# A change to a kernel

A Trainium2 kernel in raw Bass. Each change is traced through the code before it is run; then its result is given, and at the end why.

## The inputs

From the reference program:

~~~python
D_MODEL = 1024
BATCH = 1
SEQ = 256
DEPTH = 1
GRID_W = 64
CTX_LEN = 256
RMS_EPS = 1e-6
SHORT_CONV = 3
D_HYENA = 512
HYENA_ORDER = 2
HYENA_EMB_BANDS = 16
HYENA_EMB_DIM = 1 + 2 * HYENA_EMB_BANDS
HYENA_FILTER_HIDDEN = 64
HYENA_DECAY_TARGET = 1e-2
HYENA_MIN_DECAY = math.log(HYENA_DECAY_TARGET) / 1.5
HYENA_MAX_DECAY = math.log(HYENA_DECAY_TARGET) / 0.3
MLSTM_HEADS = 4
MLSTM_HEAD_DIM = 128
D_MLSTM = MLSTM_HEADS * MLSTM_HEAD_DIM
MLSTM_CHUNK = 128
N_BRANCHES = 2
HY_COLS = (HYENA_ORDER + 1) * D_HYENA
ML_COLS = 4 * D_MLSTM
GATE_COLS = 4 * MLSTM_HEADS
MERGE_COLS = N_BRANCHES * D_MODEL
ML_START = HY_COLS
GATE_START = ML_START + ML_COLS
MERGE_START = GATE_START + GATE_COLS
D_IN_PROJ = MERGE_START + MERGE_COLS
N_EXPERTS = 16
EC_CAPACITY_FACTOR = 2
D_FF_EXPERT = 2 * D_MODEL
DEPTH_2 = 2
HEAD_DIM = 64
ATTN_GROUPS = ((128, 1), (512, 4), (2048, 16))
N_GROUPS = len(ATTN_GROUPS)
HEADS_PER_GROUP = 6
N_ATTN_HEADS = N_GROUPS * HEADS_PER_GROUP
def setup_inputs(seed=0):
    out = dict(first_inputs(seed))
    for name, value in second_inputs(seed + 1).items():
        if name != "x":
            out[name + "_2"] = value
    return out
def setup_inputs(seed=0):
    import zlib
    import numpy as np
    out = dict(_drawn_inputs(seed))
    spreads = {}
    factors = {'b_ada': 3.164,
     'norm_mix_g': 8.0,
     'norm_ffn_g': 38.953,
     'hy_f_b1': 8.0,
     'hy_f_w2': 2.803,
     'hy_f_b2': 7.081,
     'hy_f_w3': 2.897,
     'ml_norm_g': 64.0,
     'rel_bias_2': 8.0,
     'b_in_2': 8.0,
     'ctx': 8.0,
     'c_ctx': 8.0,
     'b_in': 4.856,
     'ml_conv': 8.0,
     'w_branch_ml': 2.889,
     'final_norm_g': 2.704}
    for name, (base, spread) in spreads.items():
        noise = np.random.default_rng([zlib.crc32(name.encode()), seed]).standard_normal(out[name].shape)
        drawn = base * np.exp(spread * noise) if base else spread * noise
        out[name] = __import__('jax').numpy.asarray(drawn.astype(out[name].dtype))
    for name, factor in factors.items():
        out[name] = (out[name] * factor).astype(out[name].dtype)
    return out
~~~

## The kernel

This version passes the check below. Parts that the changes do not touch are left out, as marked.

~~~python
from contextlib import ExitStack
import numpy as np
import concourse.bass as bass
from concourse import mybir
F32 = mybir.dt.float32
F32R = mybir.dt.float32r
ACT = mybir.ActivationFunctionType
ALU = mybir.AluOpType
AX = mybir.AxisListType
P = 128
T = 256
D = 1024
KD = D // P
# ... lines 14 to 24 left out
ML0, GATE0, MERGE0 = 1536, 3584, 3600
# ... lines 26 to 39 left out
C_ADA, C_NMIX, C_NFFN, C_BIN, C_BMERGE = 0, 48, 56, 64, 92
D_HYC, D_MLC, D_MLG, D_C, D_CC, D_HSKIP = 0, 36, 60, 64, 72, 80
# ... lines 42 to 47 left out
        self.first, self.engine, self.count, self.per = {}, [], [], {"A": 0, "V": 0}
    def add(self, name, n, engines="V"):
        self.first[name] = len(self.engine)
        for i in range(n):
            e = engines[i % len(engines)]
            self.per[e] += 1
            self.engine.append(e)
            self.count.append(self.per[e])
# ... lines 56 to 59 left out
        self.count[u] = self.count[v] - 1
    def at(self, name, i=0):
        return self.first[name] + i
# ... lines 63 to 107 left out
def plan_units():
    u = Units()
    u.add("packs", 2)
# ... lines 111 to 156 stand in the diff
    u.add("h2T", 4, "AV")
    u.add("route", 1)
    u.add("bc5", 2, "AV")
# ... lines 160 to 163 left out
def kernel_program(nc, a, k, out):
    U = plan_units()
    with ExitStack() as ctx:
        def sb(name, cols, rows=P):
# ... lines 168 to 170 left out
        bank = [ctx.enter_context(nc.psum_tensor(f"bank{i}", [P, 512], F32)) for i in range(8)]
# ... lines 172 to 185 left out
        ident = sb("ident", P)
        colA = sb("colA", P)
# ... lines 188 to 191 left out
        def region(off, *dims):
            n = int(np.prod(dims))
            v = arena[:, off:off + n]
            if len(dims) == 2:
                return v.rearrange("p (a b) -> p a b", a=dims[0])
            if len(dims) == 3:
                return v.rearrange("p (a b c) -> p a b c", a=dims[0], b=dims[1])
            if len(dims) == 4:
                return v.rearrange("p (a b c d) -> p a b c d", a=dims[0], b=dims[1], c=dims[2])
            return v
# ... lines 202 to 205 left out
        hT3 = hT[:].rearrange("p (k t) -> p k t", k=KD)
        ones = sb("ones", P)
        filtK = region(0, 2, 2, 2, 512)
        filt = region(4096, 2, 2, 2, 512)
        gates = region(4096, 16, T)
        adarow = region(8192, 4, 512)
        zhy = region(8192, 12, T)
        win = region(10240, 2, 2, 512)
        w3 = region(17424, 2048)
        qT = region(11264, 4, T)
# ... lines 216 to 220 left out
        hcT = region(17424, KD, T)
        kw = region(17424, 2, 2, 512)
# ... lines 223 to 229 stand in the diff
        dft = region(24616, 2, 2, T)
# ... lines 231 to 235 left out
        sTad = region(27688, 8, 32)
        YB = region(27688, 4, T)
# ... lines 238 to 247 stand in the diff
        sel = region(6144, 2, CAP)
# ... lines 249 to 297 left out
        adacol = sb("adacol", 96)
        adaT = adacol[:].rearrange("p (j s) -> p j s", s=2)
# ... lines 300 to 307 left out
        selsum = sb("selsum", 2)
# ... lines 309 to 353 left out
        landed = [sem(f"slot{i}_landed") for i in range(RING)]
        expert_landed = [sem(f"expert{i}_landed") for i in range(XRING)]
        half_landed = [sem(f"half{i}_landed") for i in range(RING)]
        def w_cols(w, c0, width):
            v = w.rearrange("(k p) c -> p k c", p=P)[:, :, c0:c0 + width]
            h = v.shape[1] // 2
            return [((0, h * width), v[:, 0:h]), ((h * width, (v.shape[1] - h) * width), v[:, h:])]
        def w_rows(w, r0, nk):
            v = w[r0:r0 + nk * P].rearrange("(k p) c -> p k c", p=P)
            h = (nk + 1) // 2
# ... lines 364 to 389 stand in the diff
        PER_EXPERT = 12
# ... lines 391 to 400 left out
        def add_half(key, src, unit, part=False):
# ... lines 402 to 451 left out
        def slot(n, *dims):
            o = (n % RING) * SLOT
            v = ring[:, o:o + int(np.prod(dims))]
            return v.rearrange("p (k c) -> p k c", k=dims[0])
        def arrived(eng, n):
            eng.wait_ge(landed[n % RING], 32 * (n // RING + 1))
        freed = {"A": s["freed_act"], "V": s["freed_dve"]}
        def wait_emptied(eng, name, n=None):
            last = {}
            i0 = U.first[name]
            total = n
            if total is None:
                later = [f for f in U.first.values() if f > i0]
                total = (min(later) if later else len(U.engine)) - i0
            for u in range(i0, i0 + total):
                last[U.engine[u]] = U.count[u]
            for e, v in last.items():
                eng.wait_ge(freed[e], v)
        block = ctx.enter_context(nc.Block())
        @block.sync
        def _(sp):
            def load(n, parts):
                for (off, size), src in parts:
                    o = (n % RING) * SLOT + off
                    dst = ring[:, o:o + size]
                    if len(src.shape) == 3:
                        dst = dst.rearrange("p (k c) -> p k c", k=src.shape[1])
                    sp.dma_start(dst, src).then_inc(landed[n % RING], 16)
            for dst, src in first_loads:
                sp.dma_start(dst, src).then_inc(s["packs_landed"], 16)
            for dst, src in filter_loads:
                sp.dma_start(dst, src).then_inc(s["filt_landed"], 16)
            for dst, src in window_loads:
                sp.dma_start(dst, src).then_inc(s["x_landed"], 16)
            for n, (parts, last) in enumerate(slots):
                if n >= RING:
                    sp.wait_ge(s["unit_done"], slots[n - RING][1] + 1)
                load(n, parts)
            def expert_load(e, c, place=None):
                place = c if place is None else place
                n = 2 if c < 8 else 4
# ... lines 493 to 499 stand in the diff
            expert_load(0, 3)
            sp.wait_ge(s["merged_ready"], 4)
            expert_load(0, 4)
            sp.wait_ge(s["unit_done"], U.at("out1", 1) + 1)
            expert_load(0, 5)
            sp.wait_ge(s["unit_done"], U.at("out1", 3) + 1)
            expert_load(0, 6)
            wait_emptied(sp, "out1")
            expert_load(0, 7)
            with sp.Fori(0, EXPERTS - 2, 2) as e:
                for c in range(XRING, XRING + 2 * PER_EXPERT):
                    sp.wait_ge(s["slots_used"], e * PER_EXPERT + (c - XRING + 1))
# ... lines 512 to 579 left out
        def _(act):
            A = nc.scalar
            chain = [0]
            def link(ins):
                chain[0] += 1
                ins.then_inc(s["act_step"], 1)
                act.wait_ge(s["act_step"], chain[0])
            def take(name, i=0):
                u = U.at(name, i)
                assert U.engine[u] == "A", name
                act.wait_ge(s["unit_done"], u + 1)
                return bank[u % 8]
            def give(ins):
                ins.then_inc(s["freed_act"], 1)
            def root(k, dst, src):
                act.wait_ge(s["var_ready"], k)
                A.activation(dst, src, ACT.Sqrt).then_inc(s["sqrt_ready"], 1)
            for dst, src in table_loads:
                act.dma_start(dst, src).then_inc(s["tables_landed"], 16)
# ... lines 599 to 601 left out
            A.activation(sTad[:, :, 1], colB[:, D_CC:D_CC + 8], ACT.Silu).then_inc(s["silu_c"], 1)
            act.wait_ge(s["filt_landed"], 16 * len(filter_loads))
            act.wait_ge(s["sin_arg1"], 1)
# ... lines 605 to 618 stand in the diff
                if U.engine[U.at("filtK", i)] == "A":
# ... lines 620 to 634 left out
            def raw(name, n, tile0, k):
                for i in range(n):
                    b = take(name, i)
                    if k + i >= 4:
                        act.wait_ge(s["conv_done"], k + i - 3)
                    for j in range(2):
                        c = C_BIN + tile0 + 2 * i + j
                        ins = A.activation(praw[:, (k + i) % 4, j], b[:, j * T:(j + 1) * T], ACT.Identity,
                                           bias=colA[:, c:c + 1])
                    ins.then_inc(s["freed_act"], 1)
            def silu_conv(k, dst):
                act.wait_ge(s["conv_done"], k + 1)
# ... lines 647 to 677 stand in the diff
            for i in range(2):
                b = take("o", i)
                for j in range(2):
# ... lines 681 to 690 stand in the diff
                        act.wait_ge(s["freed_dve"], U.count[U.at(f"num{h - 1}.{t}")])
                    for d in range(2):
                        c = 16 + (d * 2 + t) * 4 + h
# ... lines 694 to 720 stand in the diff
            A.activation(affn.rearrange("p t e -> p (t e)"), affn.rearrange("p t e -> p (t e)"), ACT.Exp).then_inc(s["aff_exp"], 1)
            give(A.copy(bc5[:, 0:512], take("bc5", 0)[:]))
            def expert(e):
# ... lines 724 to 726 left out
                A.copy(ysb, bank[0][:, 0:T]).then_inc(s["y_evac"], 1)
# ... lines 728 to 750 left out
            def norm_root(t):
                nroot[0] += 1
                act.wait_ge(s["var_ready"], nroot[0])
                A.activation(sm[:, 8 + t:9 + t], sm[:, 25 + 2 * t:26 + 2 * t], ACT.Sqrt,
                             bias=cst[:, 2:3]).then_inc(s["sqrt_ready"], 1)
# ... lines 756 to 825 left out
        def _(dve):
            V = nc.vector
            chain = [0]
            def link(ins):
                chain[0] += 1
                ins.then_inc(s["dve_step"], 1)
                dve.wait_ge(s["dve_step"], chain[0])
            def take(name, i=0):
                u = U.at(name, i)
                assert U.engine[u] == "V", name
                dve.wait_ge(s["unit_done"], u + 1)
                return bank[u % 8]
            def give(ins):
                ins.then_inc(s["freed_dve"], 1)
            def tt(o, i0, i1, op=ALU.mult):
                return V.tensor_tensor(o, i0, i1, op)
# ... lines 842 to 848 left out
            V.tensor_copy(colA[:, 0:108], b[:, 0:108]).then_inc(s["freed_dve"], 1)
# ... lines 850 to 867 left out
            dve.sem_inc(s["freed_dve"], 1)
# ... lines 869 to 871 left out
            dve.sem_inc(s["freed_dve"], 1)
# ... lines 873 to 885 left out
            dve.wait_ge(s["freed_dve"], U.count[U.at("filt", 7)])
            for o in range(2):
                link(tt(filt[0:1, 0, o, 0], filt[0:1, 0, o, 0], skipb[:, o * 512:(o + 1) * 512], ALU.add))
            for t in range(2):
                for o in range(2):
                    link(tt(Utmp[:, 0], filt[:, t, o, 0], filt[:, t, o, 1], ALU.subtract))
# ... lines 892 to 905 stand in the diff
            link(tt(sm[:, 4:8], mv[:, :, 0], mv[:, :, 0]))
            link(tt(sm[:, 4:8], sm[:, 4:8], mv[:, :, 1], ALU.add))
# ... lines 908 to 919 stand in the diff
            for t in range(2):
                ins = V.tensor_scalar(xn[:, t], x3[:, t], sm[:, 12 + t:13 + t], None, ALU.mult)
            ins.then_inc(s["x_norm"], 1)
            for i in range(8):
                if U.engine[U.at("filtK", i)] == "V":
                    b = take("filtK", i)
                    o, f, q = i // 4, (i // 2) % 2, i % 2
                    give(V.tensor_scalar(filtK[:, o, q, f], b[:], dftw[:, f:f + 1], None, ALU.mult))
            ada_columns(0)
# ... lines 929 to 935 stand in the diff
# ... lines 936 to 942 left out
            dve.wait_ge(s["unit_done"], U.at("hx", 3) + 1)
# ... lines 944 to 947 left out
            def conv(k, dst, wc, stride, rows, last_unit):
                dve.wait_ge(s["freed_act"], U.count[last_unit])
                src = praw[:, k % 4]
                L = T // rows
                for j in range(2):
                    link(V.tensor_scalar(dst[:, j], src[:, j], colB[:, wc + stride + j:wc + stride + j + 1], None, ALU.mult))
                for j in range(2):
                    y = dst[:, j].rearrange("p (r l) -> p r l", r=rows)
                    v = src[:, j].rearrange("p (r l) -> p r l", r=rows)
                    link(stt(y[:, :, 1:L], v[:, :, 0:L - 1], colB[:, wc + j:wc + j + 1], y[:, :, 1:L], ALU.mult, ALU.add))
                for j in range(2):
                    y = dst[:, j].rearrange("p (r l) -> p r l", r=rows)
                    v = src[:, j].rearrange("p (r l) -> p r l", r=rows)
                    c = wc + 2 * stride + j
                    ins = stt(y[:, :, 0:L - 1], v[:, :, 1:L], colB[:, c:c + 1], y[:, :, 0:L - 1], ALU.mult, ALU.add)
                    if j == 0:
                        link(ins)
                ins.then_inc(s["conv_done"], 1)
            b = take("reltab")
            give(tt(relbuf, b[0:AH, 0:384], distmask, ALU.add))
            dve.wait_ge(s["freed_dve"], U.count[U.at("reltab")])
            dve.sem_inc(s["rel_ready"], 1)
            conv(0, kT[:, 0:2], D_MLC + 4, 8, 4, U.at("kx", 0))
            conv(1, kT[:, 2:4], D_MLC + 6, 8, 4, U.at("kx", 1))
# ... lines 972 to 980 stand in the diff
                            b_rows[:, 0:512].rearrange("p (h c) -> p h c", h=4), ALU.add))
            b = take("mgate")
            link(tt(gl[:, 0:64].rearrange("p (s c) -> p s c", s=4), b[:, 0:64].rearrange("p (s c) -> p s c", s=4),
                    b_rows[:, 512:528].unsqueeze(1).broadcast_to([P, 4, 16]), ALU.add))
            for d in range(2):
                link(V.tensor_scalar(nlf[:, :, d], G4[:, :, 2 * d + 1], -1.0, 0.0, ALU.mult, ALU.max))
# ... lines 987 to 1000 stand in the diff
            link(V.tensor_reduce(rsm[:, 0:2], rw(1).rearrange("p (d t) -> p d t", d=2), AX.X, ALU.max))
# ... lines 1002 to 1005 left out
            dve.sem_inc(s["w_row_arg"], 1)
            give(V.tensor_copy(rw(2), take("xrow", 0)[0:4, :]))
            give(V.tensor_copy(rw(3), take("xrow", 1)[0:4, :]))
            dve.wait_ge(s["freed_dve"], U.count[U.at("xrow", 1)])
# ... lines 1010 to 1012 left out
# ... lines 1013 to 1027 stand in the diff
                    w0 = 48 + (d * 2 + i) * 4
                    ins = tt(kw[:, d, i].rearrange("p (h c) -> p h c", h=4), b[:].rearrange("p (h c) -> p h c", h=4),
                             mcols[:, w0:w0 + 4].unsqueeze(2).broadcast_to([P, 4, P]))
# ... lines 1031 to 1036 stand in the diff
            dve.sem_inc(s["cols_ready"], 1)
            dve.sem_inc(s["freed_dve"], 1)
            def w_distance(h):
                b = take(f"mb{h}")
                if h >= 2:
                    dve.wait_ge(s["unit_done"], U.at(f"num{h - 2}.1") + 1)
                elif h == 0:
                    dve.wait_ge(s["unit_done"], U.at("hc", 3) + 1)
# ... lines 1045 to 1053 left out
                dve.sem_inc(s["freed_dve"], 1)
# ... lines 1055 to 1093 left out
            for o in range(2):
# ... lines 1095 to 1100 left out
                for f in range(2):
# ... lines 1102 to 1104 left out
                    tt(Utmp[:, 1], bc_[:], Ks).then_inc(s["freed_dve"], 1)
                    link(tt(Utmp[:, 2], bs[:], Ks))
                    tt(Utmp[:, 3], bs[:], Kr).then_inc(s["freed_dve"], 1)
                    dve.wait_ge(s["freed_dve"], U.count[U.at(f"uf{o}", 2 * f + 1)])
                    link(tt(Y[:, 0, f], Utmp[:, 0], Utmp[:, 2], ALU.subtract))
                    link(tt(Y[:, 1, f], Utmp[:, 1], Utmp[:, 3], ALU.add))
                dve.sem_inc(s["y_spec"], 1)
                for i in range(2):
# ... lines 1113 to 1130 stand in the diff
                tt(mtmp[:, 1], bb[:], gb).then_inc(s["freed_dve"], 1)
                dve.wait_ge(s["freed_dve"], U.count[U.at(f"bra{c}", 1)])
                tt(merged[:, 2 * c:2 * c + 2].rearrange("p c t -> p (c t)"), mtmp[:, 0], mtmp[:, 1], ALU.add).then_inc(s["merged_ready"], 1)
            dve.wait_ge(s["freed_act"], U.count[U.at("bc2", 0)])
            for i in range(4):
                n, t = divmod(i, 2)
                b = take("out1", i)
                dve.wait_ge(s["freed_dve"], U.count[U.at("out1", i)] - 1)
# ... lines 1139 to 1141 left out
                dve.wait_ge(s["freed_dve"], U.count[U.at("out1", i)])
# ... lines 1143 to 1166 left out
            dve.sem_inc(s["freed_dve"], 1)
# ... lines 1168 to 1175 left out
            def select(e):
                tt(aff1, affT, ident[0:16, bass.ds(e, 1)].broadcast_to([16, T])).then_inc(s["row_masked"], 1)
                dve.wait_ge(s["row_spread"], e + 1)
                row = bank[3][:, T:2 * T]
# ... lines 1180 to 1238 left out
            for n in range(4):
                cols = slice(n * T, (n + 1) * T)
# ... lines 1241 to 1244 left out
            for h in range(2):
                cols = slice(h * 512, h * 512 + 512)
# ... lines 1247 to 1288 left out
                        dve.sem_inc(s["freed_dve"], 1)
# ... lines 1290 to 1432 left out
        def _(pe):
            M = nc.tensor
            def open_unit(name, i=0):
                u = U.at(name, i)
                if u >= 8:
                    v = u - 8
                    pe.wait_ge(freed[U.engine[v]], U.count[v])
                return bank[u % 8]
            def close(ins):
                ins.then_inc(s["unit_done"], 1)
            def mm(o, l, r, first=True, last=True):
                return M.matmul(o, l, r, start=first, stop=last)
            def tr(o, i):
                return M.transpose(o, i, ident[:])
            def gemm_T(name, i, w, cols, xT, nk=KD):
                b = open_unit(name, i)
                for j, c in enumerate(cols):
# ... lines 1450 to 1458 stand in the diff
                for i in range(n):
                    if ready and i % 2 == 0:
                        pe.wait_ge(ready, count + i // 2 + 1)
# ... lines 1462 to 1480 left out
            for i in range(8):
                t, c = divmod(i, 4)
# ... lines 1483 to 1506 stand in the diff
                o, f, q = i // 4, (i // 2) % 2, i % 2
# ... lines 1508 to 1516 left out
            pe.wait_ge(s["ctx_norm"], 1)
# ... lines 1518 to 1523 stand in the diff
                for i in range(width // 256):
                    gemm_T(name, i0 + i, w, (256 * i, 256 * i + P), xT, nk)
            b = open_unit("reltab")
# ... lines 1527 to 1535 stand in the diff
            wg = w_gate[:].rearrange("p (k c) -> p k c", k=KD)
            for i, act_ in enumerate((hT3, hcT)):
                for t in range(2):
                    for q in range(KD):
# ... lines 1540 to 1548 stand in the diff
                for d in range(2):
# ... lines 1550 to 1553 left out
                for d in range(2):
                    for t in range(2):
                        o = b[0:4, d * T + t * P:d * T + (t + 1) * P]
                        mm(o, G4[:, 2 * i + t, 2 * d], ident[:], True, False)
# ... lines 1558 to 1565 stand in the diff
                for t in range(2):
# ... lines 1567 to 1573 stand in the diff
                b = open_unit("kcn", t)
# ... lines 1575 to 1581 stand in the diff
                b = open_unit("state", h)
                for d in range(2):
                    for t in range(2):
# ... lines 1585 to 1590 stand in the diff
                for d in range(2):
# ... lines 1592 to 1595 left out
            wait_emptied(pe, "state")
            pe.wait_ge(s["qk_ready"], 6)
            for h in range(HEADS):
                b = open_unit(f"mb{h}")
                close(mm(b[:], sel4[0:4, h * P:(h + 1) * P], rw(4)))
                b = open_unit(f"sT{h}")
# ... lines 1602 to 1607 stand in the diff
                    b = open_unit(f"num{h}.{t}")
                    if t == 0:
                        wait_emptied(pe, f"sT{h}")
                    for d in range(2):
                        keys = [i for i in range(2) if (i <= t if d == 0 else i >= t)]
                        for i in keys:
# ... lines 1614 to 1621 stand in the diff
                for j in range(2):
# ... lines 1623 to 1626 left out
            for o in range(2):
# ... lines 1628 to 1635 left out
                for f in range(2):
                    for q in range(2):
                        b = open_unit(f"uf{o}", 2 * f + q)
# ... lines 1639 to 1645 stand in the diff
                    for j in range(2):
                        n = 0
                        for q in range(2):
                            for f in range(2):
                                ins = mm(b[:, j * T:(j + 1) * T], Y[:, q, f, (2 * i + j) * P:(2 * i + j + 1) * P], dft[:, q, f],
# ... lines 1651 to 1664 stand in the diff
            wait_emptied(pe, "hT")
# ... lines 1666 to 1676 stand in the diff
                for j in range(2):
# ... lines 1678 to 1798 left out
            def chunk_N(name, i0, n, width, xT, made=None):
                banks = [open_unit(name, i0 + t) for t in range(2)]
                steps = 2 if width == 512 else 1
                nk = KD // steps
# ... lines 1803 to 1976 left out
    tt = np.linspace(0.0, 1.0, T, dtype=f)[:, None]
# ... lines 1978 to 2024 left out
def kernel(**inputs):
# ... lines 2026 to 2035 left out
    by_rows = lambda v: v.reshape(-1, P, KD).transpose(0, 2, 1).reshape(-1, P)
# ... lines 2037 to 2056 left out
~~~

## The check

Each version is built for the chip and then run in the instruction-level simulator with its race detector on. The run must end, and the outputs must be finite and agree with the reference within bounds. A version can fail by a data race, a semaphore race, a deadlock, NaN or inf, wrong values, a read of memory that it has not written, or a refusal by the build. The simulator fills memory that was never written with NaN and refuses most reads of bytes that still belong to an earlier tile.

## Change 1, to the kernel above

~~~diff
--- before.py
+++ after.py
@@ -111,46 +111,54 @@
     u.add("sin1", 1)
     u.add("sin2", 1)
     u.add("filt", 8)
-    u.add("ada0", 4, "AV")
+    for i in range(4):
+        u.add(f"ada0.{i}", 1, "AV"[i % 2])
     u.add("filtK", 8, "AV")
-    u.add("adacol0", 1)
+    u.add("adacol0", 4)
     u.add("hx", 4, "AV")
     u.add("hc", 4, "AV")
     u.add("reltab", 1)
     u.add("kx", 2, "A")
     u.add("kc", 2, "A")
-    u.add("ada1", 4, "AV")
+    u.add("ada1.0", 1, "A")
     u.add("vx", 2)
+    u.add("ada1.1", 1)
     u.add("vc", 2)
     u.add("mgate", 1)
-    u.add("adacol1", 1)
+    u.add("ada1.2", 1, "A")
     u.add("q", 2, "A")
-    u.add("ada2", 4, "AV")
+    u.add("ada1.3", 1)
     u.add("crow", 2)
     u.add("xrow", 2)
     u.add("hy0", 2, "A")
-    u.add("adacol2", 1)
+    u.add("adacol1", 4)
+    u.add("ada2.0", 1, "A")
     u.add("wcol", 1)
     u.add("hy1", 2, "A")
+    u.add("ada2.1", 1)
     u.add("kcn", 2)
     u.add("hy2", 2, "A")
+    u.add("ada2.2", 1, "A")
     u.add("state", 4, "A")
     u.add("o", 2, "A")
+    u.add("ada2.3", 1)
+    u.add("adacol2", 4)
+    u.add("bc2", 2, "AV")
     u.add("cols", 1)
     for h in range(HEADS):
         u.add(f"mb{h}", 1)
         u.add(f"sT{h}", 1)
+        u.add(f"mergeA{h}", 1, "A")
         for t in range(2):
             u.add(f"inter{h}.{t}", 1, "A")
             u.add(f"num{h}.{t}", 1)
-    u.add("mergeA", 4, "A")
+    u.add("merge0", 2, "A")
     u.add("hT", 2)
     for o in range(2):
         u.add(f"uT{o}", 2, "AV")
         u.add(f"uf{o}", 4)
-        u.add(f"merge{o}", 2, "A")
+        u.add(f"mergeB{o}", 1, "A")
         u.add(f"yo{o}", 2)
-    u.add("bc2", 2, "AV")
     for c in range(4):
         u.add(f"bra{c}", 2)
     u.add("out1", 4)
@@ -223,7 +231,7 @@
         Y = region(17424, 2, 2, 512)
         vx = region(19472, 2, 4, 129)
         vc = region(20504, 2, 4, 129)
-        unat = region(20504, 2, 512)
+        unat = region(21536, 2, 512)
         CA = region(21536, 4, 2, 129)
         oT = region(22568, 4, T)
         tri = region(23592, 2, 2, T)
@@ -238,10 +246,10 @@
         kcT = region(28712, 4, T)
         Utmp = region(25640, 4, 512)
         merged = region(0, 8, T)
-        bc2 = region(2048, D)
+        bc2 = region(28712, D)
         hm = region(25640, 8, P)
         hsq = region(26664, 8, P)
-        tmpB = region(28712, 2, 2, 129)
+        tmpB = region(27688, 2, 2, 129)
         mtmp = region(21536, 3, 512)
         diag = region(20504, 8, P)
         xn2 = region(4096, 2, D)
@@ -364,26 +372,37 @@
             return [((0, h * D), v[:, 0:h]), ((h * D, (nk - h) * D), v[:, h:])]
         w_in, w_ada = a["w_in"][0], a["w_ada"][0]
         slots = []
-        def ada_slots(batch):
-            for i in range(4):
-                slots.append((w_cols(w_ada, 512 * (4 * batch + i), 512), U.at(f"ada{batch}", i)))
-        ada_slots(0)
-        slots.append((w_cols(w_in, ML0 + 512, 512), U.at("kc", 1)))
-        ada_slots(1)
-        slots.append((w_cols(w_in, ML0 + 1024, 512), U.at("vc", 1)))
-        slots.append((w_cols(w_in, ML0, 512), U.at("q", 1)))
-        ada_slots(2)
-        for c0, last in ((0, U.at("hy0", 1)), (512, U.at("hy1", 1)), (1024, U.at("hy2", 1)),
-                         (ML0 + 1536, U.at("o", 1)),
-                         (MERGE0, U.at("mergeA", 1)), (MERGE0 + 512, U.at("mergeA", 3)),
-                         (MERGE0 + 1024, U.at("merge0", 1)), (MERGE0 + 1536, U.at("merge1", 1))):
-            slots.append((w_cols(w_in, c0, 512), last))
+        S_ADA = {}
+        def ada_slot(batch, i):
+            S_ADA[batch, i] = len(slots)
+            slots.append((w_cols(w_ada, 512 * (4 * batch + i), 512), U.at(f"ada{batch}.{i}")))
+        def in_slot(c0, unit, i=0):
+            slots.append((w_cols(w_in, c0, 512), U.at(unit, i)))
+            return len(slots) - 1
+        for i in range(4):
+            ada_slot(0, i)
+        S_KC = in_slot(ML0 + 512, "kc", 1)
+        ada_slot(1, 0)
+        S_V = in_slot(ML0 + 1024, "vc", 1)
+        ada_slot(1, 1)
+        ada_slot(1, 2)
+        S_Q = in_slot(ML0, "q", 1)
+        ada_slot(1, 3)
+        S_HY = []
+        for i in range(3):
+            S_HY.append(in_slot(512 * i, f"hy{i}", 1))
+            ada_slot(2, i)
+        S_O = in_slot(ML0 + 1536, "o", 1)
+        ada_slot(2, 3)
+        S_MERGE = [in_slot(MERGE0 + 512 * i, name, j) for i, (name, j) in
+                   enumerate((("mergeA1", 0), ("mergeA3", 0), ("merge0", 1), ("mergeB1", 0)))]
+        S_BR = len(slots)
         slots.append((w_rows(a["w_branch_hy"][0], 0, 4), U.at("bra3", 1)))
         slots.append((w_rows(a["w_branch_ml"][0], 0, 4), U.at("bra3", 1)))
         slots.append((w_cols(a["w_out"][0], 0, 512), U.at("out1", 1)))
         slots.append((w_cols(a["w_out"][0], 512, 512), U.at("out1", 3)))
         N_PRE = len(slots)
-        S_ADA, S_KC, S_V, S_Q, S_HY, S_O, S_MERGE, S_BR, S_OUT = (0, 5, 11), 4, 9, 10, 15, 18, 19, 23, 25
+        S_OUT = S_BR + 2
         E1 = a["w_exp1"][0].rearrange("e (p k) f -> e p k f", p=P)
         E3 = a["w_exp3"][0].rearrange("e (p k) f -> e p k f", p=P)
         E2 = a["w_exp2"][0].rearrange("e (r p c) f -> e r p c f", p=P, c=4)
@@ -493,7 +512,7 @@
                 src = E2[e, c - 8] if c >= 8 else (E1, E3)[c // 4][e, :, 2 * (c % 4):2 * (c % 4) + 2]
                 sp.dma_start(expert_slot(place, n), src).then_inc(expert_landed[place % XRING], 16)
             expert_load(0, 0)
-            sp.wait_ge(s["unit_done"], U.at("bc2", 1) + 1)
+            sp.wait_ge(s["unit_done"], U.at("yo1", 1) + 1)
             expert_load(0, 1)
             sp.wait_ge(s["unit_done"], U.at("bra3", 1) + 1)
             expert_load(0, 2)
@@ -605,14 +624,13 @@
             A.activation(sv[0:64, 1], sv[0:64, 0], ACT.Sin).then_inc(s["sin1_ready"], 1)
             act.wait_ge(s["sin_arg2"], 1)
             A.activation(sv[0:64, 3], sv[0:64, 2], ACT.Sin).then_inc(s["sin2_ready"], 1)
-            def ada_rows(batch):
-                for i in range(4):
-                    if U.engine[U.at(f"ada{batch}", i)] == "A":
-                        b = take(f"ada{batch}", i)
-                        if batch:
-                            act.wait_ge(s["unit_done"], U.at(f"adacol{batch - 1}") + 1)
-                        give(A.copy(adarow[:, i], b[:]))
-            ada_rows(0)
+            def ada_row(batch, i):
+                b = take(f"ada{batch}.{i}")
+                if batch:
+                    act.wait_ge(s["unit_done"], U.at(f"adacol{batch - 1}", 3) + 1)
+                give(A.copy(adarow[:, i], b[:]))
+            ada_row(0, 0)
+            ada_row(0, 2)
             root(1, sm[:, 8:12], sm[:, 4:8])
             act.wait_ge(s["tables_landed"], 16 * len(table_loads))
             for i in range(8):
@@ -647,31 +665,33 @@
                 A.activation(dst, dst, ACT.Silu).then_inc(s["qk_ready"], 1)
             raw("kx", 2, 16, 0)
             raw("kc", 2, 16, 2)
-            ada_rows(1)
+            ada_row(1, 0)
             silu_conv(0, kT[:, 0:2])
             silu_conv(1, kT[:, 2:4])
             silu_conv(2, kcT[:, 0:2])
             silu_conv(3, kcT[:, 2:4])
-            raw("q", 2, 12, 4)
             act.wait_ge(s["softplus_arg"], 1)
             link(A.activation(gl[:, 96:128], gl[:, 96:128], ACT.Exp, scale=-1.0))
             A.activation(gl[:, 96:128], gl[:, 96:128], ACT.Ln, bias=cst[:, 1:2]).then_inc(s["softplus_l"], 1)
+            ada_row(1, 2)
+            raw("q", 2, 12, 4)
             silu_conv(4, qT[:, 0:2])
             silu_conv(5, qT[:, 2:4])
-            ada_rows(2)
             act.wait_ge(s["w_row_arg"], 1)
             for d in range(2):
                 ins = A.activation(rw(5)[:, d * T:(d + 1) * T], rw(1)[:, d * T:(d + 1) * T], ACT.Exp,
                                    bias=rsm[:, 2 + d:3 + d])
             ins.then_inc(s["w_row"], 1)
             raw("hy0", 2, 0, 6)
-            raw("hy1", 2, 4, 8)
+            ada_row(2, 0)
             act.wait_ge(s["inter_arg"], 1)
             for d in range(2):
                 A.activation(rw(0)[:, d * T:(d + 1) * T], rw(4)[:, d * T:(d + 1) * T], ACT.Exp, scale=-1.0,
                              bias=rsm[:, 4 + d:5 + d])
             A.activation(rw(2), rw(2), ACT.Exp).then_inc(s["inter_rows"], 1)
+            raw("hy1", 2, 4, 8)
             raw("hy2", 2, 8, 10)
+            ada_row(2, 2)
             for i in range(4):
                 b = take("state", i)
                 give(A.copy(CA[:, i].rearrange("p d c -> p (d c)"), b[:, 0:258]))
@@ -681,10 +701,21 @@
                     c = C_BIN + 24 + 2 * i + j
                     ins = A.activation(oT[:, 2 * i + j], b[:, j * T:(j + 1) * T], ACT.Sigmoid, bias=colA[:, c:c + 1])
                 give(ins)
+            wait_emptied(act, "kcn")
+            give(A.copy(bc2[:, 0:512], take("bc2", 0)[:]))
+            def merge_gates(name, n, g0):
+                for i in range(n):
+                    b = take(name, i)
+                    for j in range(2):
+                        m = g0 + 2 * i + j
+                        ins = A.activation(gates[:, m], b[:, j * T:(j + 1) * T], ACT.Sigmoid,
+                                           bias=colA[:, C_BMERGE + m:C_BMERGE + m + 1])
+                    give(ins)
             act.wait_ge(s["cols_ready"], 2)
             for h in range(HEADS):
                 act.wait_ge(s["w_arg"], h + 1)
                 A.activation(W[:, h % 2], W[:, h % 2], ACT.Exp, scale=-1.0).then_inc(s["w_exp"], 1)
+                merge_gates(f"mergeA{h}", 1, 2 * h)
                 for t in range(2):
                     b = take(f"inter{h}.{t}")
                     if h:
@@ -694,27 +725,14 @@
                         ins = A.activation(tmpB[:, t, d], b[:, d * 129:(d + 1) * 129], ACT.Identity,
                                            scale=mcols[:, c:c + 1])
                     give(ins)
-            def merge_gates(name, n, g0):
-                for i in range(n):
-                    b = take(name, i)
-                    for j in range(2):
-                        m = g0 + 2 * i + j
-                        ins = A.activation(gates[:, m], b[:, j * T:(j + 1) * T], ACT.Sigmoid,
-                                           bias=colA[:, C_BMERGE + m:C_BMERGE + m + 1])
-                    give(ins)
-            merge_gates("mergeA", 4, 0)
             root(2, sm[:, 40:48], sm[:, 32:40])
+            merge_gates("merge0", 2, 8)
             for o in range(2):
                 b = take(f"uT{o}", 0)
-                if o == 0:
-                    wait_emptied(act, "cols")
-                    wait_emptied(act, "state")
-                else:
+                if o:
                     act.wait_ge(s["unit_done"], U.at("uf0", 3) + 1)
                 give(A.copy(unat[:, 0], b[:]))
-                merge_gates(f"merge{o}", 2, 8 + 4 * o)
-            act.wait_ge(s["unit_done"], U.at("yo1", 1) + 1)
-            give(A.copy(bc2[:, 0:512], take("bc2", 0)[:]))
+                merge_gates(f"mergeB{o}", 1, 12 + 2 * o)
             root(3, sm[:, 8:10], sm[:, 4:6])
             modulate("h2T", hT3, 16, 0, 24)
             act.wait_ge(s["soft_arg"], 1)
@@ -892,14 +910,13 @@
                     link(tt(filt[:, t, o, 0], filt[:, t, o, 0], filt[:, t, o, 1], ALU.add))
                     link(V.tensor_copy(filt[:, t, o, 1], Utmp[:, 0]))
             dve.sem_inc(s["filt_sum"], 1)
-            def ada_rows(batch):
-                for i in range(4):
-                    if U.engine[U.at(f"ada{batch}", i)] == "V":
-                        b = take(f"ada{batch}", i)
-                        if batch:
-                            dve.wait_ge(s["unit_done"], U.at(f"adacol{batch - 1}") + 1)
-                        give(V.tensor_copy(adarow[:, i], b[:]))
-            ada_rows(0)
+            def ada_row(batch, i):
+                b = take(f"ada{batch}.{i}")
+                if batch:
+                    dve.wait_ge(s["unit_done"], U.at(f"adacol{batch - 1}", 3) + 1)
+                give(V.tensor_copy(adarow[:, i], b[:]))
+            ada_row(0, 1)
+            ada_row(0, 3)
             dve.wait_ge(s["small_landed"], 16 * len(other_loads))
             mean_square(ctxn, 2, 2)
             mv = sm[:, 16:24].rearrange("p (t c) -> p t c", c=2)
@@ -908,12 +925,16 @@
             link(V.tensor_scalar(sm[:, 4:8], sm[:, 4:8], EPS, None, ALU.add))
             dve.sem_inc(s["var_ready"], 1)
             def ada_columns(batch):
-                b = take(f"adacol{batch}")
                 c0 = 16 * batch
-                for j in range(2):
-                    ins = tt(adaT[:, c0:c0 + 16, j], b[:, 0:32].rearrange("p (c j) -> p c j", j=2)[:, :, j],
-                             colA[:, c0:c0 + 16], ALU.add)
-                link(ins)
+                for i in range(4):
+                    b = take(f"adacol{batch}", i)[:].rearrange("p (c g s) -> p c s g", c=4, g=4)[:, :, 0:2]
+                    give(V.tensor_reduce(adaT[:, c0 + 4 * i:c0 + 4 * i + 4], b, AX.X, ALU.add))
+                dve.wait_ge(s["freed_dve"], U.count[U.at(f"adacol{batch}", 3)])
+                link(tt(adaT[:, c0:c0 + 16], adaT[:, c0:c0 + 16], colA[:, c0:c0 + 16].unsqueeze(2).broadcast_to([P, 16, 2]), ALU.add))
+            def make_diag(chunk, dst, signal):
+                for d in range(8):
+                    ins = V.tensor_scalar(dst[:, d], ident[:], adaT[:, 8 * chunk + d, 0:1], None, ALU.mult)
+                ins.then_inc(signal, 1)
             def gains(g0, j, r0, gc):
                 link(stt(gcol[:, g0:g0 + 8], adaT[:, r0:r0 + 8, j], 1.0, colA[:, gc:gc + 8], ALU.add, ALU.mult))
             inv_root(1, sm[:, 4:8], sm[:, 8:12], sm[:, 12:16])
@@ -929,7 +950,6 @@
             gains(0, 0, 8, C_NMIX)
             gains(8, 1, 8, C_NMIX)
             dve.sem_inc(s["m_ready"], 1)
-            dve.sem_inc(s["freed_dve"], 1)
             def modulate(name, dst3, g0, src, sh0=0):
                 for i in range(4):
                     if U.engine[U.at(name, i)] == "V":
@@ -972,9 +992,10 @@
             dve.wait_ge(s["rel_saved"], 16)
             conv(2, kcT[:, 0:2], D_MLC + 4, 8, 1, U.at("kc", 0))
             conv(3, kcT[:, 2:4], D_MLC + 6, 8, 1, U.at("kc", 1))
-            ada_rows(1)
             dve.wait_ge(s["vaug_ones"], 1)
             for name, dst in (("vx", vx), ("vc", vc)):
+                if name == "vc":
+                    ada_row(1, 1)
                 for t in range(2):
                     b = take(name, t)
                     give(tt(dst[:, t, :, 0:128], b[:].rearrange("p (h c) -> p h c", h=4),
@@ -987,14 +1008,12 @@
                 link(stt(wk[:, :, d], G4[:, :, 2 * d + 1], -1.0, G4[:, :, 2 * d + 1], ALU.mult, ALU.max))
             dve.sem_inc(s["softplus_arg"], 1)
             dve.sem_inc(s["freed_dve"], 1)
-            ada_columns(1)
-            dve.sem_inc(s["freed_dve"], 1)
-            conv(4, qT[:, 0:2], D_MLC + 0, 8, 4, U.at("q", 0))
-            conv(5, qT[:, 2:4], D_MLC + 2, 8, 4, U.at("q", 1))
             dve.wait_ge(s["softplus_l"], 1)
             link(tt(gl[:, 64:96], gl[:, 64:96], gl[:, 96:128], ALU.add))
             dve.sem_inc(s["lf_ready"], 1)
-            ada_rows(2)
+            conv(4, qT[:, 0:2], D_MLC + 0, 8, 4, U.at("q", 0))
+            conv(5, qT[:, 2:4], D_MLC + 2, 8, 4, U.at("q", 1))
+            ada_row(1, 3)
             give(V.tensor_copy(rw(0), take("crow", 0)[0:4, :]))
             give(V.tensor_copy(rw(1), take("crow", 1)[0:4, :]))
             dve.wait_ge(s["freed_dve"], U.count[U.at("crow", 1)])
@@ -1013,15 +1032,14 @@
             link(tt(rw(2), rw(2), rw(4), ALU.subtract))
             dve.sem_inc(s["inter_arg"], 1)
             link(V.tensor_scalar(tri, tri, -BIG, BIG, ALU.mult, ALU.add))
-            ada_columns(2)
-            gains(16, 0, 32, C_NFFN)
-            dve.sem_inc(s["freed_dve"], 1)
             conv(6, zhy[:, 0:2], D_HYC + 0, 12, 4, U.at("hy0", 0))
             conv(7, zhy[:, 2:4], D_HYC + 2, 12, 4, U.at("hy0", 1))
+            ada_columns(1)
             link(V.tensor_copy(mcols[:, 48:64], take("wcol")[:, 0:16]))
             dve.sem_inc(s["freed_dve"], 1)
             conv(8, zhy[:, 4:6], D_HYC + 4, 12, 4, U.at("hy1", 0))
             conv(9, zhy[:, 6:8], D_HYC + 6, 12, 4, U.at("hy1", 1))
+            ada_row(2, 1)
             for i in range(2):
                 b = take("kcn", i)
                 for d in range(2):
@@ -1031,6 +1049,13 @@
                 give(ins)
             conv(10, zhy[:, 8:10], D_HYC + 8, 12, 4, U.at("hy2", 0))
             conv(11, zhy[:, 10:12], D_HYC + 10, 12, 4, U.at("hy2", 1))
+            dve.wait_ge(s["unit_done"], U.at("state", 3) + 1)
+            make_diag(2, diag, s["bc_diag"])
+            ada_row(2, 3)
+            ada_columns(2)
+            gains(16, 0, 32, C_NFFN)
+            wait_emptied(dve, "kcn")
+            give(V.tensor_copy(bc2[:, 512:1024], take("bc2", 1)[:]))
             b = take("cols")
             link(V.tensor_copy(mcols[:, 0:48], b[:, 0:48]))
             link(V.tensor_scalar(mcols[:, 16:32], mcols[:, 16:32], float(DH) ** -0.5, None, ALU.mult))
@@ -1113,18 +1138,12 @@
                     b = take(f"yo{o}", i)
                     give(tt(zhy[:, 2 * i:2 * i + 2].rearrange("p c t -> p (c t)"), b[:],
                             zhy[:, 4 * (o + 1) + 2 * i:4 * (o + 1) + 2 * i + 2].rearrange("p c t -> p (c t)")))
-            def make_diag(chunk, dst, signal):
-                for d in range(8):
-                    ins = V.tensor_scalar(dst[:, d], ident[:], adaT[:, 8 * chunk + d, 0:1], None, ALU.mult)
-                ins.then_inc(signal, 1)
-            make_diag(2, diag, s["bc_diag"])
-            give(V.tensor_copy(bc2[:, 512:1024], take("bc2", 1)[:]))
             for c in range(4):
                 ba, bb = take(f"bra{c}", 0), take(f"bra{c}", 1)
                 ga = gates[:, 2 * c:2 * c + 2].rearrange("p c t -> p (c t)")
                 gb = gates[:, 8 + 2 * c:8 + 2 * c + 2].rearrange("p c t -> p (c t)")
                 if c == 0:
-                    wait_emptied(dve, "merge1")
+                    wait_emptied(dve, "mergeB1")
                 else:
                     dve.wait_ge(s["merged_ready"], c)
                 tt(mtmp[:, 0], ba[:], ga).then_inc(s["freed_dve"], 1)
@@ -1450,9 +1469,11 @@
                     for q in range(nk):
                         ins = mm(b[:, j * T:(j + 1) * T], w[:, q, c:c + P], xT[:, q], q == 0, q == nk - 1)
                 close(ins)
-            def gemm_N(name, i, w, width, xT, t, nk=KD):
+            def gemm_N(name, i, w, width, xT, t, nk=KD, made=None):
                 b = open_unit(name, i)
                 for q in range(nk):
+                    if made and q % 2 == 0:
+                        pe.wait_ge(made, q // 2 + 1)
                     ins = mm(b[:, 0:width], xT[:, q, t * P:(t + 1) * P], w[:, q, 0:width], q == 0, q == nk - 1)
                 close(ins)
             def turn(name, src3, n=4, ready=None, count=0):
@@ -1483,24 +1504,27 @@
                 b = open_unit("filt", i)
                 close(mm(b[:], sv[0:64, 3, t * P:(t + 1) * P], w3[0:64, 512 * c:512 * c + 512]))
             pe.wait_ge(s["silu_c"], 1)
-            def ada_product(batch):
+            def ada_product(batch, i):
+                arrived(pe, S_ADA[batch, i])
+                w = slot(S_ADA[batch, i], 8, 512)
+                b = open_unit(f"ada{batch}.{i}")
+                for q in range(2):
+                    for g in range(4):
+                        ins = mm(b[32 * g:32 * g + 32, :], sTad[:, 2 * g + q], w[:, 2 * g + q], q == 0, q == 1)
+                close(ins)
+            def ada_turn(batch):
                 for i in range(4):
-                    arrived(pe, S_ADA[batch] + i)
-                    w = slot(S_ADA[batch] + i, 8, 512)
-                    b = open_unit(f"ada{batch}", i)
-                    for q in range(2):
-                        for g in range(4):
-                            ins = mm(b[32 * g:32 * g + 32, :], sTad[:, 2 * g + q], w[:, 2 * g + q], q == 0, q == 1)
+                    wait_emptied(pe, f"ada{batch}.{i}")
+                for i in range(4):
+                    b = open_unit(f"adacol{batch}", i)
+                    row = adarow[:, 2 * (i // 2):2 * (i // 2) + 2].rearrange("p a b -> p (a b)")
+                    by_rows = 2 * batch + i // 2 in (3, 4)
+                    for c in range(4):
+                        d = 4 * (i % 2) + c
+                        ins = tr(b[:, c * P:(c + 1) * P], row[:, d:D:8] if by_rows else row[:, d * P:(d + 1) * P])
                     close(ins)
-            def ada_turn(batch):
-                wait_emptied(pe, f"ada{batch}")
-                b = open_unit(f"adacol{batch}")
-                for c in range(16):
-                    row = adarow[:, 2 * (c // 8):2 * (c // 8) + 2].rearrange("p a b -> p (a b)")
-                    by_rows = 2 * batch + c // 8 in (3, 4)
-                    ins = mm(b[:, 2 * c:2 * c + 2], row[:, c % 8:D:8] if by_rows else row[:, (c % 8) * P:(c % 8 + 1) * P], selsum[:])
-                close(ins)
-            ada_product(0)
+            for i in range(4):
+                ada_product(0, i)
             pe.wait_ge(s["filt_sum"], 1)
             pe.wait_ge(s["tables_landed"], 16 * len(table_loads))
             for i in range(8):
@@ -1518,6 +1542,12 @@
             turn("hc", xn)
             wait_emptied(pe, "hx")
             wait_emptied(pe, "hc")
+            def spread(name, dg):
+                for n in range(2):
+                    b = open_unit(name, n)
+                    for d in range(4):
+                        ins = mm(b[:, d * P:(d + 1) * P], ones[:], dg[:, 4 * n + d])
+                    close(ins)
             def gemm_slot_T(n, name, i0, xT, nk=KD, width=512):
                 arrived(pe, n)
                 w = slot(n, nk, width)
@@ -1527,9 +1557,11 @@
             close(mm(b[0:AH, 0:384], rel_bias, onehot))
             gemm_slot_T(S_KC, "kx", 0, hT3)
             gemm_slot_T(S_KC, "kc", 0, hcT)
-            ada_product(1)
+            ada_product(1, 0)
             arrived(pe, S_V)
             for name, act_ in (("vx", hT3), ("vc", hcT)):
+                if name == "vc":
+                    ada_product(1, 1)
                 for t in range(2):
                     gemm_N(name, t, slot(S_V, 8, 512), 512, act_, t)
             b = open_unit("mgate")
@@ -1540,9 +1572,9 @@
                         ins = mm(b[:, (2 * i + t) * 16:(2 * i + t + 1) * 16], act_[:, q, t * P:(t + 1) * P], wg[:, q],
                                  q == 0, q == KD - 1)
             close(ins)
-            ada_turn(1)
+            ada_product(1, 2)
             gemm_slot_T(S_Q, "q", 0, hT3)
-            ada_product(2)
+            ada_product(1, 3)
             pe.wait_ge(s["lf_ready"], 1)
             for name, i in (("crow", 1), ("xrow", 0)):
                 b = open_unit(name, 0)
@@ -1558,8 +1590,9 @@
                         for q in range(2):
                             ins = mm(o, nlf[:, 2 * i + q, d], tri[:, d, q, t * P:(t + 1) * P], False, q == 1)
                 close(ins)
-            gemm_slot_T(S_HY, "hy0", 0, hT3)
-            ada_turn(2)
+            gemm_slot_T(S_HY[0], "hy0", 0, hT3)
+            ada_turn(1)
+            ada_product(2, 0)
             pe.wait_ge(s["w_row"], 1)
             b = open_unit("wcol")
             for d in range(2):
@@ -1567,7 +1600,8 @@
                     c = (d * 2 + t) * 4
                     ins = mm(b[:, c:c + 4], rw(5)[:, d * T + t * P:d * T + (t + 1) * P], ident[0:4, 0:4])
             close(ins)
-            gemm_slot_T(S_HY + 1, "hy1", 0, hT3)
+            gemm_slot_T(S_HY[1], "hy1", 0, hT3)
+            ada_product(2, 1)
             pe.wait_ge(s["qk_ready"], 4)
             wait_emptied(pe, "wcol")
             for t in range(2):
@@ -1575,7 +1609,8 @@
                 for h in range(4):
                     ins = tr(b[:, h * P:(h + 1) * P], kcT[:, h, t * P:(t + 1) * P])
                 close(ins)
-            gemm_slot_T(S_HY + 2, "hy2", 0, hT3)
+            gemm_slot_T(S_HY[2], "hy2", 0, hT3)
+            ada_product(2, 2)
             wait_emptied(pe, "kcn")
             wait_emptied(pe, "vc")
             for h in range(4):
@@ -1585,6 +1620,10 @@
                         ins = mm(b[:, d * 129:(d + 1) * 129], kw[:, d, t, h * P:(h + 1) * P], vc[:, t, h], t == 0, t == 1)
                 close(ins)
             gemm_slot_T(S_O, "o", 0, hT3)
+            ada_product(2, 3)
+            ada_turn(2)
+            pe.wait_ge(s["bc_diag"], 1)
+            spread("bc2", diag)
             pe.wait_ge(s["inter_rows"], 1)
             b = open_unit("cols")
             for kind, r in enumerate((3, 0, 2)):
@@ -1602,6 +1641,8 @@
                 for i in range(2):
                     ins = mm(b[:, i * T:(i + 1) * T], kT[:, h, i * P:(i + 1) * P], qT[:, h])
                 close(ins)
+                arrived(pe, S_MERGE[h // 2])
+                gemm_T(f"mergeA{h}", 0, slot(S_MERGE[h // 2], KD, 512), (256 * (h % 2), 256 * (h % 2) + P), hT3)
                 for t in range(2):
                     b = open_unit(f"inter{h}.{t}")
                     close(mm(b[:, 0:258], qT[:, h, t * P:(t + 1) * P], CA[:, h].rearrange("p d c -> p (d c)")))
@@ -1614,8 +1655,7 @@
                             ins = mm(b[:, d * 129:(d + 1) * 129], W[:, h % 2, 2 * d + i, t * P:(t + 1) * P], vx[:, i, h],
                                      i == keys[0], i == keys[-1])
                     close(ins)
-            gemm_slot_T(S_MERGE, "mergeA", 0, hT3)
-            gemm_slot_T(S_MERGE + 1, "mergeA", 2, hT3)
+            gemm_slot_T(S_MERGE[2], "merge0", 0, hT3)
             pe.wait_ge(s["hm_ready"], 1)
             for i in range(2):
                 b = open_unit("hT", i)
@@ -1639,7 +1679,8 @@
                         for t in range(2):
                             ins = mm(b[:], dft[:, q, t, f * P:(f + 1) * P], unat[:, t], t == 0, t == 1)
                         close(ins)
-                gemm_slot_T(S_MERGE + 2 + o, f"merge{o}", 0, hT3)
+                arrived(pe, S_MERGE[3])
+                gemm_T(f"mergeB{o}", 0, slot(S_MERGE[3], KD, 512), (256 * o, 256 * o + P), hT3)
                 pe.wait_ge(s["y_spec"], o + 1)
                 for i in range(2):
                     b = open_unit(f"yo{o}", i)
@@ -1651,14 +1692,6 @@
                                          n == 0, n == 3)
                                 n += 1
                     close(ins)
-            def spread(name, dg):
-                for n in range(2):
-                    b = open_unit(name, n)
-                    for d in range(4):
-                        ins = mm(b[:, d * P:(d + 1) * P], ones[:], dg[:, 4 * n + d])
-                    close(ins)
-            pe.wait_ge(s["bc_diag"], 1)
-            spread("bc2", diag)
             arrived(pe, S_BR)
             arrived(pe, S_BR + 1)
             wait_emptied(pe, "yo1")
@@ -1666,11 +1699,10 @@
             for c in range(4):
                 for m, z in ((0, zhy), (1, YB)):
                     gemm_T(f"bra{c}", m, slot(S_BR + m, 4, D), (256 * c, 256 * c + P), z, 4)
-            pe.wait_ge(s["merged_ready"], 4)
             for n in range(2):
                 arrived(pe, S_OUT + n)
                 for t in range(2):
-                    gemm_N("out1", 2 * n + t, slot(S_OUT + n, 8, 512), 512, merged, t)
+                    gemm_N("out1", 2 * n + t, slot(S_OUT + n, 8, 512), 512, merged, t, KD, s["merged_ready"] if n + t == 0 else None)
             pe.wait_ge(s["xn2_ready"], 1)
             for i in range(4):
                 b = open_unit("h2T", i)
~~~

### Trace

1. The diff in order.
 - Plan: `ada{b}` becomes `ada{b}.{i}`, spread between other units. `adacol{b}` grows from 1 to 4 units, `bc2` moves before `cols`, and `mergeA`/`merge1` become `mergeA{h}`, `merge0` and `mergeB{o}`.
 - Regions: `unat` to 21536, `bc2` to 28712, `tmpB` to 27688.
 - Slots: rebuilt through `ada_slot` and `in_slot`, with lists of slot numbers.
 - Sync: the second expert load now waits on `yo1`.
 - ACT: `ada_row(batch, i)` calls are interleaved; the Softplus steps, `bc2` and the merge gates move.
 - DVE: `ada_columns` reduces four transposed banks; conv 6 and 7 now run before `ada_columns(1)`; `make_diag` moves up.
 - PE: `ada_product(batch, i)`, `ada_turn` by transposes, `spread` moves, and `gemm_N` gains `made`.

2. Does the new column sum give the old values? `ada` row i holds 512 columns on partitions 32g+s. `tr(b[:, c*P:(c+1)*P], row[...])` puts partition 32g+s at column 128c+32g+s. The view `"p (c g s) -> p c s g"` with c=4, g=4 has s=32, and `[:, :, 0:2]` reduced over g gives [P,4,2], the shape of `adaT[:, c0+4i:c0+4i+4]`. For i=0, c=0 the chunk is d=0; for i=1, c=3, d=7 gives index 7; for i=3, c=3, row pair 1 and d=7 give index 15. The indices agree, and a VectorE read from PSUM into SBUF is legal.

3. Do plan order and PE order agree around the moved units? The PE issues kc, ada1.0, vx, ada1.1, vc, mgate, ada1.2, q, ada1.3, crow, xrow, hy0, `ada_turn(1)`, ada2.0, wcol, hy1, ada2.1, kcn, hy2, ada2.2, state, o, ada2.3, adacol2, bc2, cols. The plan lists the same order, so `u % 8` stays consistent.

4. Can ACT, DVE and PE wait in a circle? ACT runs `raw("hy0")`, then `ada_row(2, 0)`, which needs adacol1.3 and ada2.0. The PE's `ada_turn(1)` needs ada1.0 to ada1.3 emptied. DVE empties ada1.1 before vc and ada1.3 before crow, and ACT empties ada1.2 before q. DVE sets `inter_arg` before conv 6, so ACT passes it after `ada_row(2, 0)`. `raw("hy1", 2, 4, 8)` wants `conv_done` 5 and 6, which conv 4 and 5 give. `bc_diag` comes from DVE after state 3 and before `ada_row(2, 3)`, and the PE needs it only after ada2.3 and adacol2; adacol2 needs ada2.3 emptied, which DVE does right after the diagonal. No circle appears in these lines.

5. Are the moved regions free? `diag` (20504 to 21528) lies on `vc`, last read by the state matmuls; `dve.wait_ge(s["unit_done"], U.at("state", 3) + 1)` covers it. `bc2` (28712 to 29736) lies on `kcT`; `wait_emptied(..., "kcn")` on both engines follows the transposes that read it. `unat` (21536 to 22560) lies on `CA`. Its readers are the inter units, and ACT takes all of them before its own `unat` write; DVE's half is in left-out lines. `tmpB` (27688 to 28204) lies on `sTad`, last read by ada2.3, earlier on the PE than any inter unit.

6. What about the buffer whose address did not change? `adarow = region(8192, 4, 512)` covers 8192 to 10240. `zhy = region(8192, 12, T)` covers 8192 to 11264. So `zhy[:, 0:2]` is 8192 to 8704, the bytes of `adarow[:, 0]`, and `zhy[:, 2:4]` is 8704 to 9216, the bytes of `adarow[:, 1]`.

7. In the version before, DVE ran `ada_columns(2)`, hence waited for adacol2, before `conv(6, zhy[:, 0:2], ...)`. All reads of `adarow` were over by then. The diff removes that line from ahead of conv 6 and puts `ada_columns(1)` after conv 7, with batch 2 later still.

8. Does anything order conv 6 with `ada_turn(1)`? The write in conv 6 waits on `freed_act` at `U.count[hy0 0]`, an ACT evacuation, then on DVE's own links. The PE issues adacol1 after hy0 and reads `adarow[:, 0:2]` in adacol1.0 and .1. Its waits are `wait_emptied` for ada1.0 to ada1.3 and `open_unit` on units eight back. For adacol1.0 to .3 these are q 1, ada1.3, crow 0 and crow 1, all emptied before conv 6. DVE does not wait on adacol1 until after conv 7. Hence a DVE write and PE reads of 8192 to 9216 have no semaphore between them. The Trainium skill's overview says engines run in parallel and synchronize only through semaphores.

9. Is there a second meeting? ACT's `ada_row(2, 0)` waits for ada2.0 and adacol1.3, then copies 512 columns into 8192 to 8704. No wait there names `conv_done` 7, so it is unordered with conv 6's writes to the same bytes. DVE's later `ada_row(2, 1)` replaces all of `zhy[:, 2:4]`, conv 7's result, in program order. Thus even without a detector the Hyena branch would read modulation rows, since `zhy` is next read by `uT`.

10. Could ACT's earlier waits hide the order? Between `raw("hy0")` and `ada_row(2, 0)` there is no wait; inside `raw`, k=6 and 7 wait on `conv_done` 3 and 4 only. Conv 6 would give 7. The order stays open.

11. Remaining places: `made` is passed when n + t == 0 with thresholds 1 to 4 on `merged_ready`, one per pair of chunks, matching `merged[:, 2 * c:2 * c + 2]`. `mergeB{o}` writes gates 12+2o and 13+2o, and `wait_emptied(dve, "mergeB1")` precedes their reading. Gates 8 to 11 come from `merge0` earlier on ACT. These close.

12. Weighing: steps 8 and 9 give unordered accesses to arena 8192 to 9216, by PE against DVE and by ACT against DVE, present on every schedule. Wrong `zhy` values also follow, but they show only at the end of the run, while the race detector meets the access pair midway. Lines left out could matter by rebinding `adarow` or `zhy`, or by a wait on adacol1 ahead of conv 6, and none printed does. The forecast is a data race.

Verdict before the run: it fails with a data race (chance of passing: 4 in 100).

### Result

The version failed with a data race.

~~~text
RaceCondition: Single-core race (core 0)
READ(arena_sb) without proper synchronization with prior op WRITE(arena_sb) which is DVE instruction #141, but this READ is only synchronized with DVE instructions through #127.
Prior Instruction I-2543 : DVE TensorScalarPtr wait:S[freed_act]>=19 out=[dt.float32@arena_sb_set+8192:[[29800, 128], [1, 256]]] in=[dt.float32@arena_sb_set+26664:[[29800, 128], [1, 256]], dt.float32@colB_sb_set+12:[[128, 128], [1, 1]]] op0=AluOpType.mult reverse0=False op1=AluOpType.bypass reverse1=False apply_transpose=False is_tensor_scalar_addr=False is_scalar_tensor_tensor=False is_tensor_tensor_scan=False negate_second_output=False  update:S[dve_step]++1
Current Instruction I-4754 :  PE Matmult wait:S[freed_act]>=18 out=[dt.float32@bank2_set:[[512, 128], [1, 128]]] in=[dt.float32@ident_sb_set:[[128, 128], [1, 128]], dt.float32@arena_sb_set+8192:[[29800, 128], [1, 128]]] start_tensor_calc=True stop_tensor_calc=True is_transpose=True tile_size=(128, 128) tile_position=(0, 0) 
~~~

## Why change 1 failed

Another version passed the same check. Against the failing version:

~~~diff
--- before.py
+++ after.py
@@ -216,7 +216,7 @@
         filtK = region(0, 2, 2, 2, 512)
         filt = region(4096, 2, 2, 2, 512)
         gates = region(4096, 16, T)
-        adarow = region(8192, 4, 512)
+        adarows = [region(at, 4, 512) for at in (8192, 13312, 13312)]
         zhy = region(8192, 12, T)
         win = region(10240, 2, 2, 512)
         w3 = region(17424, 2048)
@@ -628,7 +628,7 @@
                 b = take(f"ada{batch}.{i}")
                 if batch:
                     act.wait_ge(s["unit_done"], U.at(f"adacol{batch - 1}", 3) + 1)
-                give(A.copy(adarow[:, i], b[:]))
+                give(A.copy(adarows[batch][:, i], b[:]))
             ada_row(0, 0)
             ada_row(0, 2)
             root(1, sm[:, 8:12], sm[:, 4:8])
@@ -914,7 +914,7 @@
                 b = take(f"ada{batch}.{i}")
                 if batch:
                     dve.wait_ge(s["unit_done"], U.at(f"adacol{batch - 1}", 3) + 1)
-                give(V.tensor_copy(adarow[:, i], b[:]))
+                give(V.tensor_copy(adarows[batch][:, i], b[:]))
             ada_row(0, 1)
             ada_row(0, 3)
             dve.wait_ge(s["small_landed"], 16 * len(other_loads))
@@ -1517,7 +1517,7 @@
                     wait_emptied(pe, f"ada{batch}.{i}")
                 for i in range(4):
                     b = open_unit(f"adacol{batch}", i)
-                    row = adarow[:, 2 * (i // 2):2 * (i // 2) + 2].rearrange("p a b -> p (a b)")
+                    row = adarows[batch][:, 2 * (i // 2):2 * (i // 2) + 2].rearrange("p a b -> p (a b)")
                     by_rows = 2 * batch + i // 2 in (3, 4)
                     for c in range(4):
                         d = 4 * (i % 2) + c
~~~

The arithmetic is in the code. `adarow = region(8192, 4, 512)` covers 8192 to 10240 and `zhy = region(8192, 12, T)` covers 8192 to 11264. The message's write, output 8192 with `colB` at 12, is the first multiply of `conv(6, zhy[:, 0:2], D_HYC + 0, 12, 4, ...)`. Its read is the first transpose of adacol1.0, from `adarow[:, 0]`.

Conv 6 waits only for `freed_act` >= 19, hy0's first evacuation. The transpose waits for `freed_act` >= 18 (q 1) and is synchronized with DVE only through #127; the write is #141. The old code was protected by `ada_columns(2)` ahead of conv 6: DVE took adacol2 there, so all reads of `adarow` had ended. The change moves conv 6 and 7 ahead of `ada_columns(1)`.

The deciding rule, that engines order only through semaphores, comes from the Trainium skill's overview, and the message enforces it. Hunk 1 puts batches 1 and 2 at 13312, outside `zhy`; hunks 2 to 4 use that buffer in the writes and reads. This is a cure. A chip would be harmed too: `ada_row(2, 1)` and `ada_row(2, 3)` follow conv 7 and conv 9 on DVE and overwrite their results (not run).

The trace in hindsight. The forecast was right, by the right cause. Steps 6 to 8 decided it: the shared bytes, the moved `ada_columns`, and the missing wait. The message names exactly that PE and DVE pair, and its `freed_act` >= 18 agrees with step 8's q 1 eight units back. 

Step 9's second meeting, ACT's `ada_row(2, 0)` against conv 6, and the overwritten `zhy[:, 2:4]` are not named by the message (not run); the passing version has neither, since batch 2 left those bytes. The trace did not list the same overlap at 9216 to 10240, where `ada_row(2, 2)` and `ada_row(2, 3)` meet conv 8 and 9. Step 5's DVE half of the `CA` evidence rested on left-out lines; the other version's pass raised no complaint there.

To carry over. When units are rescheduled in a kernel whose regions overlap by offset, list every region that shares bytes with a moved write, and check that its last reader is still waited for before that write.
